# A change to a kernel

A Trainium2 kernel in raw Bass. Each change is traced through the code before it is run; then its result is given, and at the end why.

## The inputs

From the reference program:

~~~python
D_MODEL = 1024
BATCH = 1
SEQ = 256
DEPTH = 1
GRID_W = 64
CTX_LEN = 256
MLSTM_HEADS = 4
MLSTM_DH = 128
MLSTM_W = MLSTM_HEADS * MLSTM_DH
MLSTM_CHUNK = 64
QK_CONV = 3
N_GATES = 4 * MLSTM_HEADS
ATTN_HEADS = 8
KV_HEADS = 2
ATTN_DH = 64
ATTN_W = ATTN_HEADS * ATTN_DH
KV_W = KV_HEADS * ATTN_DH
GQA_GROUP = ATTN_HEADS // KV_HEADS
WINDOW = 128
ATTN_BLOCK = 128
ROPE_BASE = 10000.0
ROPE_AXIS_PAIRS = ATTN_DH // 4
MIX_W = MLSTM_W + ATTN_W
IN_SPLITS = (2 * MLSTM_W, 3 * MLSTM_W, 4 * MLSTM_W, 4 * MLSTM_W + N_GATES,
             4 * MLSTM_W + N_GATES + ATTN_W, 4 * MLSTM_W + N_GATES + ATTN_W + KV_W)
IN_COLS = 4 * MLSTM_W + N_GATES + ATTN_W + 2 * KV_W
D_FF = 2816
FFN_CONV = 3
EPS = 1e-6
DEPTH_2 = 2
N_EVEN = (DEPTH_2 + 1) // 2
N_ODD = DEPTH_2 // 2
CHUNK = 128
Q_BLOCK = 128
RET_HEADS = 8
RET_DK = 64
RET_DV = 64
RET_WIDTH = RET_HEADS * RET_DV
SSD_HEADS = 8
SSD_HEADDIM = 64
SSD_INNER = SSD_HEADS * SSD_HEADDIM
SSD_GROUPS = 2
SSD_STATE = 128
SSD_CONV = 5
def setup_inputs(seed=0):
    out = dict(first_inputs(seed))
    for name, value in second_inputs(seed + 1).items():
        if name != "x":
            out[name + "_2"] = value
    return out
def setup_inputs(seed=0):
    import zlib
    import numpy as np
    out = dict(_drawn_inputs(seed))
    spreads = {}
    factors = {'norm_mix': 8.0,
     'norm_ffn': 6.684,
     'qk_conv_b': 43.503,
     'mlstm_norm': 8.0,
     'attn_sink': 8.0,
     'ffn_conv_b': 8.0,
     'ssd_conv_b_2': 6.353,
     'ssd_d_2': 8.0,
     'ssd_norm_w_2': 7.917,
     'ret_gn_w_2': 8.0,
     'mla_q_norm_w_2': 8.0,
     'mla_kv_norm_w_2': 8.0,
     'final_norm_w_2': 7.741}
    for name, (base, spread) in spreads.items():
        noise = np.random.default_rng([zlib.crc32(name.encode()), seed]).standard_normal(out[name].shape)
        drawn = base * np.exp(spread * noise) if base else spread * noise
        out[name] = jnp.asarray(drawn.astype(out[name].dtype))
    for name, factor in factors.items():
        out[name] = (out[name] * factor).astype(out[name].dtype)
    return out
~~~

## The kernel

This version passes the check below. Parts that the changes do not touch are left out, as marked.

~~~python
from contextlib import ExitStack
import numpy as np
import concourse.bass as bass
from concourse import mybir
from concourse.alu_op_type import AluOpType as ALU
ACT = mybir.ActivationFunctionType
F32 = mybir.dt.float32
F32R = mybir.dt.float32r
AX_X = mybir.AxisListType.X
P = 128
D = 1024
KD = D // P
CTX = LAT = 256
TOK = CTX + LAT
TT = TOK // P
L0, L1 = CTX, TOK
EPS = 1e-6
NEG = -1e30
FF = 2816
KF = FF // P
# ... lines 21 to 25 left out
AHEAD = 2
# ... lines 27 to 29 left out
RH = 8
# ... lines 31 to 37 left out
    after = np.where(s <= t, 0.0, NEG)
# ... lines 39 to 69 left out
class Phase:
    def __init__(self, name, units, width, steps=1, takes=1, parts=1):
        self.name, self.units, self.width = name, units, width
        self.steps, self.takes, self.parts = steps, takes, parts
        self.products = units * takes // parts
    def tiles(self, u):
        return THIRDS[u % 3]
    def width_of(self, u):
        a, b = self.tiles(u)
        return self.width if self.parts == 1 else (b - a) * P
    def steps_after(self, u):
        if self.name in ("va_gates", "vm", "vr"):
            u = u // 2 * 2 + 1
        return self.first_step + (u + 1) * self.steps
def weight_phases():
# ... lines 85 to 92 left out
    out.append(Phase("ka", 2, KD * P))
    out.append(Phase("qa", 4, KD * P))
    out.append(Phase("om", 4, KD * P))
# ... lines 96 to 102 stand in the diff
    out.append(Phase("ckv", 3, KD * P))
    out.append(Phase("cq", 6, KD * P))
    out.append(Phase("uk", 2, 2 * 512, 4, 4))
# ... lines 106 to 115 left out
        f.first_unit, f.first_step, f.first_taken = unit, step, taken
# ... lines 117 to 121 left out
class Chain:
    def __init__(self, engine, sem):
        self.engine, self.sem, self.n = engine, sem, 0
    def then(self, instruction):
        self.n += 1
        instruction.then_inc(self.sem, 1)
        self.engine.wait_ge(self.sem, self.n)
def build(nc, dram, small_at, tables_at, layers=3):
    ph = weight_phases()
# ... lines 131 to 133 left out
    with ExitStack() as stack:
# ... lines 135 to 143 left out
        X = sb("X", [P, KD, TOK])
        small = sb("small", [P, max(b for _, b in small_at.values())])
        fixed = sb("fixed", [P, 3 * P])
        with (nc.sbuf_tensor("cq_hi", [P, 6, LAT], F32R) as cq_hi,
              nc.sbuf_tensor("cq_lo", [P, 6, LAT], F32R) as cq_lo,
              nc.sbuf_tensor("ckv_hi", [P, 2, TOK], F32R) as ckv_hi,
              nc.sbuf_tensor("ckv_lo", [P, 2, TOK], F32R) as ckv_lo):
# ... lines 151 to 156 left out
        std = sb("std", [P, TOK])
        token_std = sb("token_std", [P, TT])
        token_inv = sb("token_inv", [P, TT])
        token_m = sb("token_m", [P, 2, 2 * MH])
        sq_sum = sb("sq_sum", [P, TOK])
        with nc.sbuf_tensor("arena", [P, ARENA], F32) as arena:
            pass
        with (nc.sbuf_tensor("hidden_hi", [P, KF, TOK], F32R) as hidden_hi,
              nc.sbuf_tensor("hidden_lo", [P, KF, TOK], F32R) as hidden_lo):
            pass
        stack.enter_context(nc.sbuf_tensor("arena_end", [P, ARENA], F32))
        with nc.sbuf_tensor("scratch", [P, 2 * KD * TOK], F32) as scratch:
            pass
        h_hi, h_lo = sbr("h_hi", [P, KD, TOK]), sbr("h_lo", [P, KD, TOK])
        work = sb("work", [P, 3, TOK])
        spare = sb("spare", [P, SPARE])
        bank = [stack.enter_context(nc.psum_tensor(f"bank{i}", [P, 512], F32)) for i in range(3)]
# ... lines 174 to 179 left out
        def S(name, *dims):
            a, b = small_at[name]
            v = small[:, a:b]
            if dims:
                return v.rearrange("p (a b) -> p a b", a=dims[0])
            return v
# ... lines 186 to 192 left out
        (C0, room0), (C1, room1), (C2, room2) = (tables(i) for i in range(3))
        ident, ones, halves = (fixed[:, i * P:(i + 1) * P] for i in range(3))
        class Carve:
            def __init__(self, tensor, at=0, limit=ARENA):
                self.tensor, self.at, self.limit = tensor, at, limit
            def __call__(self, *dims):
                n = int(np.prod(dims))
                v = self.tensor[:, self.at:self.at + n]
                self.at += n
                assert self.at <= self.limit, self.at
                if len(dims) == 2:
                    return v.rearrange("p (a b) -> p a b", a=dims[0])
                if len(dims) == 3:
                    return v.rearrange("p (a b c) -> p a b c", a=dims[0], b=dims[1])
                return v
# ... lines 208 to 228 left out
        t1 = c(24, TOK)
        vr, y1 = c(TT, 512), c(8, TOK)
        dt, log_r, nega, decay_tmp = c(TT, 16), c(16), c(16), c(16)
        swap_r = y1[:, 0:4, :].rearrange("p a (b t) -> p (a b) t", b=2)
        conv1 = y1[:, 4:6, :]
# ... lines 234 to 247 stand in the diff
        c = Carve(spare, 0, SPARE)
        ckv, rope_s, kpe, kswap = c(2, TOK), c(4, LAT), c(TOK), c(LAT)
        rope_q = ckv.rearrange("p a (b t) -> p (a b) t", b=2)
        att2.update(peak=c(32), nmax=c(32), total=c(32), q_scale=c(2), q_minus=c(2))
        names = [
# ... lines 253 to 259 left out
            "rows_taken", "ml_bcast", "ml_s", "ml_arg", "ml_e", "ml_p", "ml_num", "ml_h", "ml_sq",
            "ml_sum", "ml_std", "ml_inv", "ml_spread", "ml_gate", "ml_y", "rope_ready",
# ... lines 262 to 268 stand in the diff
        s = {n: sem(n) for n in names}
        full = [sem(f"slot_full{i}") for i in range(SLOTS)]
# ... lines 271 to 285 left out
        def bank_of(t):
            return bank[t % BANKS]
# ... lines 288 to 345 left out
        def _(pe):
# ... lines 347 to 351 left out
            def three(out, w_h, w_l, x_h, x_l, first, last):
                pe.matmul(out, w_h, x_h, start=first, stop=False)
                pe.matmul(out, w_h, x_l, start=False, stop=False)
                return pe.matmul(out, w_l, x_h, start=False, stop=last)
# ... lines 356 to 368 left out
                last.then_inc(s["inverse_spread"], 1)
            def next_h():
# ... lines 371 to 377 stand in the diff
                def unit(u, k0, k1, order):
# ... lines 379 to 385 stand in the diff
                if gate and parts == 1:
                    first = min(BANKS, f.units)
                    for k in range(K):
                        gate(k)
                        for u in range(first):
                            if k == 0:
                                pe.wait_ge(s["split"], f.first_unit + u + 1)
# ... lines 393 to 396 left out
                for u in range(first, f.units):
                    pe.wait_ge(s["split"], f.first_unit + u + 1)
                    k0, k1 = f.tiles(u) if parts > 1 else (0, K)
# ... lines 400 to 410 left out
            def token_linear(name, K=KD, hi=None, lo=None, gate=None, after=None):
                f = ph[name]
                hi, lo = (h_hi, h_lo) if hi is None else (hi, lo)
                pair = 2 if f.steps == 2 else 1
                halves = name == "va_gates"
                for u in range(0, f.units, pair):
                    pe.wait_ge(s["split"], f.first_unit + u + pair)
                    if halves:
                        w_h, w_l = ([part_slot(x, f, k // (K // 2), K // 2)[:, k % (K // 2)] for k in range(K)]
                                    for x in (w_hi, w_lo))
                    elif pair == 2:
                        a, b = ((f.first_unit + u + i) % SLOTS for i in range(2))
                        two = slice(a, b + 1) if b > a else slice(a, None, -a)
                        w_h, w_l = ([x[:, two, 0:f.width].rearrange("p s (k n) -> p k s n", k=K)[:, k]
                                     for k in range(K)] for x in (w_hi, w_lo))
                    else:
                        w_h, w_l = ([part_slot(x, f, u, K)[:, k] for k in range(K)] for x in (w_hi, w_lo))
# ... lines 428 to 514 left out
            def attention(m, a0, heads, q, k, v):
# ... lines 516 to 548 left out
                    if a % 4 == 1 and a > 4:
                        values(a // 4 - 1)
# ... lines 551 to 571 stand in the diff
                    for i in range(TT):
                        for e in range(2):
                            h = 2 * p + e
                            q = probs[h % len(probs)]
                            lat = i >= 2
                            last = pe.matmul(b[64 * e:64 * e + 64, L0 if lat else 0:L1], v[:, i, h * 64:(h + 1) * 64],
# ... lines 578 to 644 stand in the diff
                    for i in range(TT):
                        if i >= 2:
                            pe.wait_ge(s["sd_tt"], i - 1)
                        for j in range(4):
# ... lines 649 to 664 stand in the diff
                    for i in range(TT):
                        last = pe.matmul(bank[6][:, i:i + 1], std[:, i * P:(i + 1) * P], ones[:, 0:1],
                                         start=True, stop=True)
                    last.then_inc(s["lk_sum"], 1)
                if u == 2:
                    pe.wait_ge(s["lk_inv"], 1)
                    for i in range(TT):
                        last = pe.matmul(bank[5][:, i * P:(i + 1) * P], token_inv[:, i:i + 1].to_broadcast([P, P]),
                                         ident, start=True, stop=True)
# ... lines 674 to 680 left out
            def ffn(n, t0, t1):
                feature_sums(t0, t1)
                linear(f"up{n}", t0, t1, gate=next_h())
                linear(f"down{n}", t0, t1, K=KF, hi=hidden_hi, lo=hidden_lo,
                       gate=lambda k: pe.wait_ge(s["hid_done"], KF * n + k + 1))
# ... lines 686 to 697 left out
            pe.wait_ge(s["rope_ready"], 1)
# ... lines 699 to 707 left out
            feature_sums(L0, L1)
            if layers == 1:
# ... lines 710 to 719 stand in the diff
            feature_sums(0, TOK)
            linear("ckv", 0, TOK, gate=next_h())
# ... lines 722 to 724 left out
            for u in range(f.units):
                pe.wait_ge(s["split"], f.first_unit + u + 1)
                w_h, w_l = (part_slot(x, f, u, 2) for x in (w_hi, w_lo))
# ... lines 728 to 748 left out
        def _(act):
            chain = Chain(act, s["scalar_order"])
            norms = [0]
            h_count = [0]
            rounded = [0]
            def round_next():
                q = rounded[0]
                rounded[0] += 1
                f, u = all_units[q]
                loaded(act, f, u)
                if q >= SLOTS:
                    f0, u0 = all_units[q - SLOTS]
                    act.wait_ge(s["steps"], f0.steps_after(u0))
                act.activation(part_slot(w_hi, f, u), raw_slot(f, u), ACT.Copy).then_inc(s["rounded"], 1)
# ... lines 763 to 784 left out
            def round_h(src, t0, t1):
                for k in range(KD):
                    act.wait_ge(s["h_work"], h_count[0] + k + 1)
                    act.activation(h_hi[:, k, t0:t1], src(k)[:, t0:t1], ACT.Copy).then_inc(s["h_round"], 1)
                h_count[0] += KD
# ... lines 790 to 800 left out
            def softplus_part(ready, x):
                act.wait_ge(s["lf_in"], ready)
                chain.then(act.activation(x, x, ACT.Exp))
                act.activation(x, x, ACT.Ln, bias=1.0).then_inc(s["lf_exp"], 1)
# ... lines 805 to 936 left out
            def silu_xbc(u):
                if u == 13:
                    act.wait_ge(s["taken"], ph["in1"].first_taken + 8)
                    act.wait_ge(s["steps"], ph["in1"].first_step + 12)
# ... lines 941 to 943 left out
                if 14 <= u < 22:
                    act.wait_ge(s["taken"], ph["in1"].first_taken + u - 5)
                    act.activation(t1[:, u - 6, :], t1[:, u - 6, :], ACT.Silu).then_inc(s["gn_act"], 1)
                if u >= 16:
                    act.wait_ge(s["taken"], ph["in1"].first_taken + u + 1)
                    act.activation(t1[:, u, :], conv1[:, u % 2, :], ACT.Silu).then_inc(s["conv_act"], 1)
            softplus_part(2, decay_tmp)
            act.activation(nega, S("a_log"), ACT.Exp).then_inc(s["lf_exp"], 1)
            phase("in1", silu_xbc)
            def keep_xs(i):
# ... lines 954 to 969 stand in the diff
                if h >= 3:
                    act.wait_ge(s["rt_sum"], h - 2)
# ... lines 972 to 976 left out
                act.activation(rb[h % 3], C1("far_b", 2), ACT.Exp, scale=bwd).then_inc(s["rt_e"], 1)
            act.wait_ge(s["steps"], ph["vr"].first_step + 8)
# ... lines 979 to 984 stand in the diff
                act.wait_ge(s["sd_arg"], q + 1)
                far = decay_bank(q)[:, L0:L1]
# ... lines 987 to 989 left out
                for i in range(2, TT):
                    part = e[:, 2, (i - 2) * LAT:(i - 1) * LAT]
                    last = act.activation(part, part, ACT.Exp, bias=ngs[:, d, i, h:h + 1])
# ... lines 993 to 1010 stand in the diff
            rms_std(0, TOK)
            round_next()
# ... lines 1013 to 1023 left out
            def key_squares(u):
                if u < 2:
                    act.wait_ge(s["steps"], ph["ckv"].first_step + u + 1)
# ... lines 1027 to 1084 left out
        def _(pool):
            done = [0]
            def lows(stop):
                for q in range(done[0], stop):
                    f, u = all_units[q]
                    pool.wait_ge(s["rounded"], q + 1)
                    pool.tensor_tensor(part_slot(w_lo, f, u), raw_slot(f, u), part_slot(w_hi, f, u).bitcast(F32),
                                       ALU.subtract).then_inc(s["split"], 1)
                done[0] = stop
# ... lines 1094 to 1122 stand in the diff
        def _(dve):
            chain = Chain(dve, s["vector_order"])
            then = chain.then
            norms = [0]
            h_count = [0]
            def copy(out, in_):
                return dve.tensor_scalar(out, in_, 1.0, None, ALU.mult)
            def low(out, x, hi):
                return dve.tensor_tensor(out, x, hi.bitcast(F32), ALU.subtract)
# ... lines 1132 to 1200 left out
                def lower(k):
                    dve.wait_ge(s["h_round"], h_count[0] + k + 1)
                    for a, b, m in sides:
                        last = dve.scalar_tensor_tensor(out=h_lo[:, k, a:b], in0=work[:, k % 3, a:b],
                                                        scalar=mod[:, n % 2, 24 * which + k, m:m + 1],
                                                        in1=h_hi[:, k, a:b].bitcast(F32),
                                                        op0=ALU.add, op1=ALU.subtract)
                    last.then_inc(s["h_split"], 1)
# ... lines 1209 to 1221 left out
            def each_product(name, body, start=0, stop=None):
                f = ph[name]
                takes = int(f.takes)
                for u in range(start, stop or f.units):
                    for i in range(takes):
                        product_in(f, u * takes + i)
                        body(u * takes + i, bank_of(f.first_taken + u * takes + i)).then_inc(s["taken"], 1)
                    carried(f, u)
            def taken(name):
                dve.wait_ge(s["taken"], ph[name].first_taken)
# ... lines 1232 to 1247 left out
            def minus_abs(dst, x):
                dve.scalar_tensor_tensor(out=dst, in0=x, scalar=-1.0, in1=x, op0=ALU.mult, op1=ALU.min)\
                   .then_inc(s["lf_in"], 1)
# ... lines 1251 to 1433 left out
            def mixer1():
# ... lines 1435 to 1454 left out
                lat = t1[:, 0:8, L0:L1]
                cs, sn = (C1(x).unsqueeze(1).to_broadcast([P, KD, LAT]) for x in ("cos", "sin"))
# ... lines 1457 to 1512 stand in the diff
                        dve.wait_ge(s["sd_b"], 2 * h + d + 1)
                        g = decay_bank(2 * h + d)
                        mask = C1("after" if d == 0 else "before", 2)
                        gl = g[:, L0:L1].unsqueeze(1).to_broadcast([P, 2, LAT])
                        gc = g[:, 0:L0].unsqueeze(1).to_broadcast([P, 2, LAT])
# ... lines 1518 to 1542 stand in the diff
                    dve.scalar_tensor_tensor(out=y, in0=t1[:, 16 + p, :], scalar=S("ssd_d")[:, p:p + 1],
                                             in1=bank[5 + p % 2][:, :], op0=ALU.mult, op1=ALU.add)\
# ... lines 1545 to 1585 stand in the diff
                    if p == 2:
                        return copy(kpe[LN:LQ, :], b[LN:LQ, :])
# ... lines 1588 to 1591 left out
                dve.tensor_tensor(std[:, :], work[:, 0, :], work[:, 1, :], ALU.add).then_inc(s["lk_in"], 1)
# ... lines 1593 to 1598 left out
                dve.tensor_tensor(k_lat, k_lat, k_swap, ALU.add).then_inc(s["kpe_in"], 1)
# ... lines 1600 to 1761 left out
    q0, k0, v0, o0, g0, qa0, ka0, va0 = np.split(w0, np.cumsum([m, m, m, m, 16, 512, 128]), axis=1)
# ... lines 1763 to 1812 left out
~~~

## The check

Each version is built for the chip and then run in the instruction-level simulator with its race detector on. The run must end, and the outputs must be finite and agree with the reference within bounds. A version can fail by a data race, a semaphore race, a deadlock, NaN or inf, wrong values, a read of memory that it has not written, or a refusal by the build. The simulator fills memory that was never written with NaN and refuses most reads of bytes that still belong to an earlier tile.

## Change 1, to the kernel above

~~~diff
--- before.py
+++ after.py
@@ -96,7 +96,7 @@
     out.append(Phase("out0", 8, KD * P))
     ffn(0)
     out.append(Phase("in1", 24, KD * P))
-    out.append(Phase("dt", 1, KD * 16, TT, TT))
+    out.append(Phase("dt", 1, KD * 16))
     out.append(Phase("vr", 4, KD * P, 2, 2))
     out.append(Phase("out1", 8, KD * P))
     ffn(1)
@@ -234,14 +234,19 @@
         c = Carve(spare, 0, SPARE)
         xt, dtmp, la, log_dt = c(TT, 512), c(TT, 16), c(TT, 16), c(TT, 16)
         gs, ngs = c(2, TT, RH), c(2, TT, RH)
-        grow = work[:, 0:2, :]
+        v_mean, gn_inv, sq_2 = c(2, 4), c(32), c(512)
+        grow, dt_rows = work[:, 0:2, :], std
         c = Carve(scratch, 0, 8192)
         ra = [c(3, 512) for _ in range(5)]
         rb = [y1[:, 4 + q, :].rearrange("p (a b) -> p a b", a=2) for q in range(3)]
-        ea = [ra[3], ra[4], ra[0], ra[1]]
-        c = Carve(t1.rearrange("p a b -> p (a b)"))
-        eb = [c(3, 512), c(3, 512)]
-        y_sq = vr
+        sq_r = [sq_sum[:, :], work[:, 2, :], sq_2, scratch[:, 0:512]]
+        def rows3(v):
+            return v.rearrange("p (a b) -> p a b", a=3)
+        t1_flat, vr_flat = (v.rearrange("p a b -> p (a b)") for v in (t1, vr))
+        ea = [rows3(v) for v in (t1_flat[:, 0:1536], scratch[:, 6144:7680], scratch[:, 2048:3584],
+                                 t1_flat[:, 3072:4608])]
+        eb = [rows3(v) for v in (t1_flat[:, 1536:3072], vr_flat[:, 0:1536])]
+        sn_sum, sn_one = scratch[:, 3584:4096], scratch[:, 7680:8192]
         c = Carve(arena, 0, limit(2))
         qh, kh, vl = c(LH, LAT), c(LH, TOK), c(TT, 1024)
         att2 = dict(prob=[c(512) for _ in range(3)], turned=[c(4, LAT) for _ in range(4)])
@@ -262,7 +267,7 @@
             "att_s", "att_m", "att_e", "att_p", "att_t", "att_pt", "att_o", "att_y",
             "up_conv", "up_act", "hid_done",
             "swap_done", "log_ready", "rt_sum", "sd_sum", "rt_s", "rt_e", "rt_p", "rt_o", "rt_y",
-            "gn_mid", "gn_inv", "gn_in", "gn_sum", "gn_std", "gn_act", "gn_done", "dt_ready", "dt_log", "sd_t", "sd_tt", "sd_b", "sd_s",
+            "gn_mid", "gn_inv", "gn_in", "gn_sum", "gn_spread", "gn_std", "gn_act", "gn_done", "dt_cols", "dt_ready", "dt_log", "gn_gate", "sd_t", "sd_tt", "sd_b", "sd_s",
             "sd_arg", "sd_e", "sd_p", "sd_o", "sd_y", "sn_in", "sn_sq", "sn_acc", "sn_sum", "sn_std", "sn_inv", "sn_spread",
             "lk_sq", "lk_in", "lk_sum", "lk_std", "lk_inv", "lk_spread", "lk_work", "lk_hi", "lk_done",
             "lq_act", "lq_lo", "lq_in", "lq_sum", "lq_std", "lq_scale", "rope_in", "rope_out", "kpe_in", "kpe_done"]
@@ -371,7 +376,7 @@
                 base = h_ready[0]
                 h_ready[0] += KD
                 return lambda k: pe.wait_ge(s["h_split"], base + k + 1)
-            def linear(name, t0, t1, K=KD, hi=None, lo=None, gate=None, after=None):
+            def linear(name, t0, t1, K=KD, hi=None, lo=None, M=P, gate=None, after=None):
                 f = ph[name]
                 hi, lo = (h_hi, h_lo) if hi is None else (hi, lo)
                 n, parts = t1 - t0, f.parts
@@ -379,7 +384,7 @@
                     w_h, w_l = (part_slot(x, f, u, k1 - k0) for x in (w_hi, w_lo))
                     t = f.first_taken + u // parts
                     for k in order:
-                        last = three(bank_of(t)[:, 0:n], w_h[:, k - k0], w_l[:, k - k0],
+                        last = three(bank_of(t)[0:M, 0:n], w_h[:, k - k0], w_l[:, k - k0],
                                      hi[:, k, t0:t1], lo[:, k, t0:t1], k == 0, k == K - 1)
                     return last
                 first = 0
@@ -551,21 +556,17 @@
                 values(heads // 2 - 1)
             def mixer1():
                 def ret_scores(p):
-                    if p:
-                        pe.wait_ge(s["rt_p"], 2 * p)
-                    for i in range(2):
-                        for e in range(2):
-                            r = slice(64 * e, 64 * e + 64)
-                            pe.matmul(bank[3 * e + i][:, :], t1[r, 4 + p, i * P:(i + 1) * P], t1[r, p, :],
-                                      start=True, stop=True)
-                    for i in range(2, TT):
-                        for e in range(2):
-                            r = slice(64 * e, 64 * e + 64)
-                            last = pe.matmul(bank[3 * e + 2][:, (i - 2) * LAT:(i - 1) * LAT],
-                                             t1[r, 4 + p, i * P:(i + 1) * P], t1[r, p, L0:L1], start=True, stop=True)
-                    last.then_inc(s["rt_s"], 1)
-                def weighted(p, v, ready, taken, out, done, probs):
-                    pe.wait_ge(ready, 2 * p + 2)
+                    for n, j in enumerate((2, 0, 1)):
+                        if p:
+                            pe.wait_ge(s["rt_p"], 3 * p - 2 + n)
+                        for i in ((j,) if j < 2 else (2, 3)):
+                            for e in range(2):
+                                r = slice(64 * e, 64 * e + 64)
+                                out = bank[3 * e + j][:, (i - 2) * LAT:(i - 1) * LAT] if j == 2 else bank[3 * e + j][:, :]
+                                last = pe.matmul(out, t1[r, 4 + p, i * P:(i + 1) * P],
+                                                 t1[r, p, L0:L1] if j == 2 else t1[r, p, :], start=True, stop=True)
+                        last.then_inc(s["rt_s"], 1)
+                def weighted(p, v, taken, out, done, probs):
                     if p >= 2:
                         pe.wait_ge(taken, p - 1)
                     b = bank[out + p % 2]
@@ -578,67 +579,100 @@
                                              q[:, 2, (i - 2) * LAT:(i - 1) * LAT] if lat else q[:, i, :],
                                              start=(i == 0), stop=(i == TT - 1))
                     last.then_inc(done, 1)
+                def ret_weighted(p):
+                    pe.wait_ge(s["rt_p"], 3 * p + 3)
+                    weighted(p, vr, s["rt_y"], 6, s["rt_o"], ra)
+                def ssd_weighted(p):
+                    pe.wait_ge(s["sd_p"], 6 * p + 6)
+                    weighted(p, xt, s["sd_y"], 5, s["sd_o"], ea)
                 def spread(q):
                     h, d = divmod(q, 2)
                     if q >= 3:
                         pe.wait_ge(s["sd_e"], q - 2)
                     pe.matmul(decay_bank(q)[:, :], ident[0:RH, h:h + 1].to_broadcast([RH, P]), grow[0:RH, d, :],
                               start=True, stop=True).then_inc(s["sd_b"], 1)
+                def ssd_scores(g):
+                    for i in range(3):
+                        if g:
+                            pe.wait_ge(s["sd_p"], 10 + i)
+                        if i < 2:
+                            last = pe.matmul(bank[i][:, :], t1[:, 20 + g, i * P:(i + 1) * P], t1[:, 22 + g, :],
+                                             start=True, stop=True)
+                        else:
+                            for n in (2, 3):
+                                last = pe.matmul(bank[2][:, (n - 2) * LAT:(n - 1) * LAT],
+                                                 t1[:, 20 + g, n * P:(n + 1) * P], t1[:, 22 + g, L0:L1],
+                                                 start=True, stop=True)
+                        last.then_inc(s["sd_s"], 1)
+                def group_spread(i):
+                    if i >= 2:
+                        pe.wait_ge(s["gn_done"], i - 1)
+                    for t in range(TT):
+                        n = 2 * (TT * i + t)
+                        for e in range(2):
+                            last = pe.matmul(bank[5 + i % 2][64 * e:64 * e + 64, t * P:(t + 1) * P],
+                                             gn_inv[:, n + e:n + e + 1].to_broadcast([P, 64]), ident,
+                                             start=True, stop=True)
+                    last.then_inc(s["gn_spread"], 1)
                 pe.wait_ge(s["rope_ready"], 2)
                 pe.wait_ge(s["taken"], ph["out1"].first_taken)
+                pe.wait_ge(s["sd_tt"], TT)
+                ret_scores(0)
+                pe.wait_ge(s["cum_taken"], 2)
+                for d in range(2):
+                    for i in range(TT):
+                        last = pe.matmul(bank[6 + d][0:RH, i * P:(i + 1) * P], gs[:, d, i, :], ident,
+                                         start=True, stop=True)
+                last.then_inc(s["rows_ready"], 1)
                 pe.wait_ge(s["rows_taken"], 2)
-                ret_scores(0)
                 for p in range(RH // 2):
                     if p + 1 < RH // 2:
                         ret_scores(p + 1)
-                    weighted(p, vr, s["rt_p"], s["rt_y"], 6, s["rt_o"], ra)
-                spread(0)
-                spread(1)
+                    else:
+                        pe.wait_ge(s["rt_p"], 12)
+                        spread(0)
+                        spread(1)
+                    ret_weighted(p)
+                ssd_scores(0)
                 pe.wait_ge(s["rt_y"], 4)
                 spread(2)
+                pe.wait_ge(s["gn_in"], 4)
                 for i in range(4):
-                    pe.matmul(bank[(0, 1, 2, 5)[i]][:, :], C1("half_mean"), y1[:, i, :], start=True, stop=True)\
-                      .then_inc(s["gn_sum"], 1)
-                for i in range(4):
-                    pe.wait_ge(s["gn_in"], i + 1)
-                    last = pe.matmul(bank[6][32 * i:32 * i + 32, :], C1("half_mean")[:, ::4], y_sq[:, i, :],
-                                     start=True, stop=True)
+                    for t in range(TT):
+                        n = 2 * (TT * i + t)
+                        last = pe.matmul(bank[5][:, n:n + 2], sq_r[i][:, t * P:(t + 1) * P], C1("half_mean")[:, ::64],
+                                         start=True, stop=True)
                 last.then_inc(s["gn_sum"], 1)
                 spread(3)
                 pe.wait_ge(s["gn_inv"], 1)
-                for i in range(4):
-                    pe.matmul(bank[(0, 1, 2, 5)[i]][:, :], halves[32 * i:32 * i + 32, :], std[32 * i:32 * i + 32, :],
-                              start=True, stop=True).then_inc(s["gn_sum"], 1)
+                group_spread(0)
+                group_spread(1)
                 spread(4)
-                pe.wait_ge(s["gn_done"], 1)
-                def ssd_scores(g):
-                    if g:
-                        pe.wait_ge(s["sd_p"], 4)
-                    for i in range(2):
-                        pe.matmul(bank[i][:, :], t1[:, 20 + g, i * P:(i + 1) * P], t1[:, 22 + g, :],
-                                  start=True, stop=True)
-                    for i in range(2, TT):
-                        last = pe.matmul(bank[2][:, (i - 2) * LAT:(i - 1) * LAT],
-                                         t1[:, 20 + g, i * P:(i + 1) * P], t1[:, 22 + g, L0:L1],
-                                         start=True, stop=True)
-                    last.then_inc(s["sd_s"], 1)
-                ssd_scores(0)
-                for p in range(RH // 2):
-                    for q in range(4 * p + 5, min(4 * p + 9, 2 * RH)):
+                group_spread(2)
+                group_spread(3)
+                pe.wait_ge(s["gn_done"], 4)
+                for p in range(3):
+                    for q in range(max(4 * p + 4, 5), 4 * p + 8):
                         spread(q)
-                    weighted(p, xt, s["sd_p"], s["sd_y"], 5, s["sd_o"], ea)
                     if p == 1:
                         ssd_scores(1)
-                pe.wait_ge(s["sn_acc"], 4)
-                for i in range(TT):
-                    last = pe.matmul(bank[5][:, i:i + 1], y_sq[:, 0, i * P:(i + 1) * P], ones[:, 0:1],
-                                     start=True, stop=True)
-                last.then_inc(s["sn_sum"], 1)
-                pe.wait_ge(s["sn_inv"], 1)
-                for i in range(TT):
-                    last = pe.matmul(bank[5][:, i * P:(i + 1) * P], token_inv[:, i:i + 1].to_broadcast([P, P]), ident,
-                                     start=True, stop=True)
-                last.then_inc(s["sn_spread"], 1)
+                    ssd_weighted(p)
+                def rest(k):
+                    if k == 0:
+                        ssd_weighted(3)
+                    if k == 2:
+                        pe.wait_ge(s["sn_acc"], 4)
+                        for i in range(TT):
+                            last = pe.matmul(bank[5][:, i:i + 1], sn_sum[:, i * P:(i + 1) * P], ones[:, 0:1],
+                                             start=True, stop=True)
+                        last.then_inc(s["sn_sum"], 1)
+                    if k == 3:
+                        pe.wait_ge(s["sn_inv"], 1)
+                        for i in range(TT):
+                            last = pe.matmul(bank[5][:, i * P:(i + 1) * P], token_inv[:, i:i + 1].to_broadcast([P, P]),
+                                             ident, start=True, stop=True)
+                        last.then_inc(s["sn_spread"], 1)
+                return rest
             def ssd_prepare(u):
                 if u == 0:
                     pe.wait_ge(s["conv_act"], 8 + 8)
@@ -649,16 +683,14 @@
                             last = pe.transpose(bank[5 + i % 2][:, j * P:(j + 1) * P],
                                                 t1[:, 16 + j, i * P:(i + 1) * P], ident)
                         last.then_inc(s["sd_t"], 1)
+                    pe.wait_ge(s["taken"], ph["vr"].first_taken)
+                    for i in range(TT):
+                        last = pe.matmul(bank[7][:, 16 * i:16 * i + 16], dt_rows[0:16, i * P:(i + 1) * P],
+                                         ident[0:16, 0:16], start=True, stop=True)
+                    last.then_inc(s["dt_cols"], 1)
+                else:
                     pe.wait_ge(s["lf_ready"], 2)
                     cumulate(la, (0, 8), RH, bank[7], C1).then_inc(s["cum_ready"], 1)
-                else:
-                    pe.wait_ge(s["cum_taken"], 2)
-                    pe.wait_ge(s["sd_tt"], TT)
-                    for d in range(2):
-                        for i in range(TT):
-                            last = pe.matmul(bank[5 + d][0:RH, i * P:(i + 1) * P], gs[:, d, i, :], ident,
-                                             start=True, stop=True)
-                    last.then_inc(s["rows_ready"], 1)
             def latent_keys(u):
                 if u == 0:
                     pe.wait_ge(s["lk_in"], 1)
@@ -710,10 +742,14 @@
                 return
             feature_sums(0, TOK)
             linear("in1", 0, TOK, gate=next_h())
-            token_linear("dt")
+            linear("dt", 0, TOK, M=16)
             token_linear("vr", after=ssd_prepare)
-            mixer1()
-            linear("out1", 0, TOK, gate=next_h())
+            ssd_rest = mixer1()
+            split_h = next_h()
+            def out1_gate(k):
+                ssd_rest(k)
+                split_h(k)
+            linear("out1", 0, TOK, gate=out1_gate)
             ffn(1, 0, TOK)
             if layers == 2:
                 return
@@ -954,16 +990,15 @@
                 act.wait_ge(s["sd_t"], i + 1)
                 act.activation(xt[:, i, :], bank[5 + i % 2][:, :], ACT.Copy).then_inc(s["sd_tt"], 1)
             phase("dt")
-            softplus_part(3, dtmp)
-            act.wait_ge(s["dt_ready"], 1)
-            act.activation(log_dt, log_dt, ACT.Ln).then_inc(s["dt_log"], 1)
             def ssd_prepare(u):
                 if u == 1:
                     for i in range(TT):
                         keep_xs(i)
+                    softplus_part(3, dtmp)
+                    act.wait_ge(s["dt_ready"], 1)
+                    act.activation(log_dt, log_dt, ACT.Ln).then_inc(s["dt_log"], 1)
             phase("vr", ssd_prepare)
             act.wait_ge(s["log_ready"], 1)
-            round_next()
             def ret_decays(h):
                 if h >= 5:
                     act.wait_ge(s["rt_o"], (h - 5) // 2 + 1)
@@ -979,6 +1014,7 @@
             act.wait_ge(s["conv_act"], 16)
             for h in range(RH):
                 ret_decays(h)
+            round_next()
             def ssd_decays(q):
                 h, d = divmod(q, 2)
                 e = ea[h % 4] if d == 0 else eb[h % 2]
@@ -993,18 +1029,21 @@
                 last.then_inc(s["sd_e"], 1)
             ssd_decays(0)
             ssd_decays(1)
-            for i in range(4):
-                act.wait_ge(s["gn_mid"], i + 1)
-                act.activation(y_sq[:, i, :], y1[:, i, :], ACT.Square).then_inc(s["gn_in"], 1)
-            act.wait_ge(s["gn_sum"], 5)
-            act.activation(std[:, :], bank[6][:, :], ACT.Sqrt, bias=EPS).then_inc(s["gn_std"], 1)
+            act.wait_ge(s["gn_sum"], 1)
+            act.activation(gn_inv, bank[5][:, 0:32], ACT.Sqrt, bias=EPS).then_inc(s["gn_std"], 1)
             for q in range(2, 2 * RH):
                 ssd_decays(q)
+            def round_y(k):
+                act.wait_ge(s["h_work"], h_count[0] + k + 1)
+                act.activation(h_hi[:, k, :], y1[:, k, :], ACT.Copy).then_inc(s["h_round"], 1)
+            for k in range(4):
+                round_y(k)
             act.wait_ge(s["sn_sum"], 1)
             act.activation(token_std[:, :], bank[5][:, 0:TT], ACT.Sqrt, scale=1.0 / 512, bias=EPS)\
                .then_inc(s["sn_std"], 1)
-            act.wait_ge(s["sd_o"], 4)
-            round_h(lambda k: y1[:, k, :], 0, TOK)
+            for k in range(4, KD):
+                round_y(k)
+            h_count[0] += KD
             act.wait_ge(s["sd_y"], 4)
             silu_cond(2)
             out_and_squares("out1", 0, TOK)
@@ -1094,29 +1133,36 @@
             if layers == 1:
                 lows(len(all_units))
                 return
-            lows(ph["out1"].first_unit + AHEAD + 1)
+            lows(ph["out1"].first_unit + AHEAD)
             for h in range(RH):
                 pool.wait_ge(s["rt_e"], h + 1)
                 near, far = ra[h % 5][:, 0:2, 0:LAT], ra[h % 5][:, 0:2, L0:L1]
                 pool.tensor_tensor(near, near, ra[h % 5][:, 2, :].rearrange("p (a b) -> p a b", a=2), ALU.mult)
                 pool.tensor_tensor(far, far, rb[h % 3], ALU.add).then_inc(s["rt_sum"], 1)
+            pool.wait_ge(s["gn_act"], 8)
+            for p in range(4):
+                pool.wait_ge(s["gn_in"], p + 1)
+                pool.tensor_tensor(y1[:, p, :], y1[:, p, :], t1[:, 8 + p, :], ALU.mult).then_inc(s["gn_gate"], 1)
             def square_sum(i):
                 pool.wait_ge(s["sn_in"], i + 1)
                 y = y1[:, 4 + i, :]
                 if i:
-                    pool.tensor_tensor(y_sq[:, i, :], y, y, ALU.mult).then_inc(s["sn_sq"], 1)
+                    pool.wait_ge(s["sn_acc"], i)
+                    pool.tensor_tensor(sn_one, y, y, ALU.mult).then_inc(s["sn_sq"], 1)
                     pool.wait_ge(s["sn_sq"], i)
-                    pool.wait_ge(s["sn_acc"], i)
-                    pool.tensor_tensor(y_sq[:, 0, :], y_sq[:, 0, :], y_sq[:, i, :], ALU.add).then_inc(s["sn_acc"], 1)
+                    pool.tensor_tensor(sn_sum, sn_sum, sn_one, ALU.add).then_inc(s["sn_acc"], 1)
                 else:
-                    pool.tensor_tensor(y_sq[:, 0, :], y, y, ALU.mult).then_inc(s["sn_acc"], 1)
+                    pool.tensor_tensor(sn_sum, y, y, ALU.mult).then_inc(s["sn_acc"], 1)
             for h in range(RH):
                 pool.wait_ge(s["sd_e"], 2 * h + 2)
                 for i in range(3):
                     last = pool.tensor_tensor(ea[h % 4][:, i, :], ea[h % 4][:, i, :], eb[h % 2][:, i, :], ALU.add)
                 last.then_inc(s["sd_sum"], 1)
-                if h in (4, 6):
-                    square_sum(h // 2 - 2)
+                if h == 1:
+                    lows(ph["out1"].first_unit + AHEAD + 1)
+                if h == 4:
+                    square_sum(0)
+            square_sum(1)
             square_sum(2)
             lows(len(all_units))
         @block.vector
@@ -1457,56 +1503,70 @@
                 dve.tensor_tensor(swap_r, swap_r, sn, ALU.mult)
                 then(dve.tensor_tensor(lat, lat, cs, ALU.mult))
                 dve.tensor_tensor(lat, lat, swap_r, ALU.add).then_inc(s["rope_ready"], 1)
-                each_product("dt", lambda p, b: dve.tensor_tensor(dt[:, p, :], b[:, 0:16], S("dt_bias"), ALU.add))
+                each_product("dt", lambda p, b: copy(dt_rows[0:16, :], b[0:16, :]))
                 taken("vr")
-                minus_abs(dtmp, dt)
-                dve.wait_ge(s["rope_ready"], 2)
                 def keep_vr(p, b):
-                    return copy(vr[:, p % TT, p // TT * 256:(p // TT + 1) * 256], b[:, 0:256])
+                    mean = v_mean[:, p % 2, :]
+                    v3 = b[:, 0:256].rearrange("p (h d) -> p h d", h=4)
+                    then(dve.reduce_sum(mean, v3, AX_X))
+                    then(dve.tensor_scalar(mean, mean, -1.0 / 64, None, ALU.mult))
+                    out = vr[:, p % TT, p // TT * 256:(p // TT + 1) * 256].rearrange("p (h d) -> p h d", h=4)
+                    return dve.tensor_tensor(out, v3, mean.unsqueeze(2).to_broadcast([P, 4, 64]), ALU.add)
                 f = ph["vr"]
                 def vr_products(a, e):
                     for p in range(a, e):
                         product_in(f, p)
                         keep_vr(p, bank_of(f.first_taken + p)).then_inc(s["taken"], 1)
-                vr_products(0, 1)
+                vr_products(0, 4)
+                dve.wait_ge(s["dt_cols"], 1)
+                then(dve.tensor_tensor(dt, bank[7][:, 0:64].rearrange("p (i c) -> p i c", i=TT),
+                                       S("dt_bias").unsqueeze(1).to_broadcast([P, TT, 16]), ALU.add))
+                minus_abs(dtmp, dt)
+                vr_products(4, 5)
                 dve.wait_ge(s["lf_exp"], 4)
                 then(dve.scalar_tensor_tensor(out=dt, in0=dt, scalar=0.0, in1=dtmp, op0=ALU.max, op1=ALU.add))
                 dve.tensor_scalar(log_dt, dt, 1e-37, None, ALU.max).then_inc(s["dt_ready"], 1)
                 dve.scalar_tensor_tensor(out=la, in0=dt, scalar=-1.0,
                                          in1=nega.unsqueeze(1).to_broadcast([P, TT, 16]),
                                          op0=ALU.mult, op1=ALU.mult).then_inc(s["lf_ready"], 1)
-                vr_products(1, 4)
+                vr_products(5, 8)
                 dve.wait_ge(s["cum_ready"], 2)
                 dve.wait_ge(s["dt_log"], 1)
                 cum = bank[7][:, 0:2 * TT * RH].rearrange("p (d i h) -> p d i h", d=2, i=TT)
                 dve.tensor_tensor(ngs, log_dt.rearrange("p i (d h) -> p d i h", d=2), cum, ALU.subtract)
                 copy(gs, cum).then_inc(s["cum_taken"], 1)
-                vr_products(4, 8)
+                taken("out1")
+                dve.wait_ge(s["rope_ready"], 2)
                 dve.wait_ge(s["rows_ready"], 2)
-                copy(grow[0:RH, 0, :], bank[5][0:RH, :])
-                copy(grow[0:RH, 1, :], bank[6][0:RH, :]).then_inc(s["rows_taken"], 1)
-                taken("out1")
+                copy(grow[0:RH, 0, :], bank[6][0:RH, :])
+                copy(grow[0:RH, 1, :], bank[7][0:RH, :]).then_inc(s["rows_taken"], 1)
+                def ret_weigh(p):
+                    for n, j in enumerate((2, 0, 1)):
+                        dve.wait_ge(s["rt_s"], 3 * p + n + 1)
+                        if n:
+                            dve.wait_ge(s["rt_p"], 3 * p + n)
+                        for e in range(2):
+                            a, b = ra[(2 * p + e) % 5], bank[3 * e + j]
+                            dve.wait_ge(s["rt_sum"], 2 * p + e + 1)
+                            if j == 2:
+                                last = dve.scalar_tensor_tensor(
+                                    out=a[:, 2, :].rearrange("p (a b) -> p a b", a=2),
+                                    in0=b[:, :].rearrange("p (a b) -> p a b", a=2), scalar=0.125,
+                                    in1=a[:, 0:2, 0:LAT], op0=ALU.mult, op1=ALU.mult)
+                            else:
+                                last = dve.scalar_tensor_tensor(out=a[:, j, :], in0=b[:, :], scalar=0.125,
+                                                                in1=a[:, j, :], op0=ALU.mult, op1=ALU.mult)
+                        last.then_inc(s["rt_p"], 1)
                 def keep_ret(p):
                     dve.wait_ge(s["rt_o"], p + 1)
                     copy(y1[:, p, :], bank[6 + p % 2][:, :]).then_inc(s["rt_y"], 1)
-                for h in range(RH):
-                    a, b = ra[h % 5], 3 * (h % 2)
-                    dve.wait_ge(s["rt_sum"], h + 1)
-                    dve.wait_ge(s["rt_s"], h // 2 + 1)
-                    then(dve.scalar_tensor_tensor(
-                        out=a[:, 2, :].rearrange("p (a b) -> p a b", a=2),
-                        in0=bank[b + 2][:, :].rearrange("p (a b) -> p a b", a=2), scalar=0.125,
-                        in1=a[:, 0:2, 0:LAT], op0=ALU.mult, op1=ALU.mult))
-                    for i in range(2):
-                        last = dve.scalar_tensor_tensor(out=a[:, i, :], in0=bank[b + i][:, :], scalar=0.125,
-                                                        in1=a[:, i, :], op0=ALU.mult, op1=ALU.mult)
-                    last.then_inc(s["rt_p"], 1)
-                    if h % 2 and h > 1:
-                        keep_ret(h // 2 - 1)
-                keep_ret(3)
+                    dve.wait_ge(s["rt_y"], p + 1)
+                    dve.tensor_tensor(sq_r[p], y1[:, p, :], y1[:, p, :], ALU.mult).then_inc(s["gn_in"], 1)
                 def decay_arguments(h):
                     if h >= 2:
                         dve.wait_ge(s["sd_sum"], h - 1)
+                    if h == 3:
+                        dve.wait_ge(s["gn_gate"], 1)
                     if h >= 4:
                         dve.wait_ge(s["sd_o"], h // 2 - 1)
                     for d, e in ((0, ea[h % 4]), (1, eb[h % 2])):
@@ -1518,25 +1578,13 @@
                         dve.tensor_tensor(e[:, 0:2, 0:L0], gc, mask, ALU.add)
                         dve.tensor_tensor(e[:, 2, :].rearrange("p (a b) -> p a b", a=2), gl, mask, ALU.add)\
                            .then_inc(s["sd_arg"], 1)
-                dve.wait_ge(s["rt_o"], 4)
+                for p in range(4):
+                    ret_weigh(p)
+                    if p:
+                        keep_ret(p - 1)
                 decay_arguments(0)
-                dve.wait_ge(s["rt_y"], 4)
-                for i in range(4):
-                    dve.wait_ge(s["gn_sum"], i + 1)
-                    dve.tensor_tensor(y1[:, i, :], y1[:, i, :], bank[(0, 1, 2, 5)[i]][:, :], ALU.subtract)\
-                       .then_inc(s["gn_mid"], 1)
-                dve.wait_ge(s["gn_std"], 1)
-                dve.reciprocal(std[:, :], std[:, :]).then_inc(s["gn_inv"], 1)
+                keep_ret(3)
                 decay_arguments(1)
-                dve.wait_ge(s["gn_mid"], 4)
-                for i in range(4):
-                    dve.wait_ge(s["gn_sum"], 6 + i)
-                    last = dve.scalar_tensor_tensor(out=y1[:, i, :], in0=bank[(0, 1, 2, 5)[i]][:, :],
-                                                    scalar=S("gn_w")[:, i:i + 1], in1=y1[:, i, :],
-                                                    op0=ALU.mult, op1=ALU.mult)
-                then(last)
-                dve.wait_ge(s["gn_act"], 8)
-                dve.tensor_tensor(y1[:, 0:4, :], y1[:, 0:4, :], t1[:, 8:12, :], ALU.mult).then_inc(s["gn_done"], 1)
                 def gate_ssd(p):
                     dve.wait_ge(s["sd_o"], p + 1)
                     y = y1[:, 4 + p, :]
@@ -1545,41 +1593,58 @@
                        .then_inc(s["sd_y"], 1)
                     dve.wait_ge(s["sd_y"], p + 1)
                     dve.tensor_tensor(y, y, t1[:, 12 + p, :], ALU.mult).then_inc(s["sn_in"], 1)
-                for h in range(RH):
+                def ssd_weigh(h):
                     q = ea[h % 4]
                     dve.wait_ge(s["sd_sum"], h + 1)
-                    dve.wait_ge(s["sd_s"], h // 4 + 1)
                     for i in range(3):
-                        last = dve.tensor_tensor(q[:, i, :], q[:, i, :], bank[i][:, :], ALU.mult)
-                    last.then_inc(s["sd_p"], 1)
-                    if h + 2 < RH:
-                        decay_arguments(h + 2)
-                    if h % 2 and h > 1:
-                        gate_ssd(h // 2 - 1)
+                        dve.wait_ge(s["sd_s"], 3 * (h // 4) + i + 1)
+                        dve.tensor_tensor(q[:, i, :], q[:, i, :], bank[i][:, :], ALU.mult).then_inc(s["sd_p"], 1)
+                def lower(k):
+                    dve.wait_ge(s["h_round"], h_count[0] + k + 1)
+                    low(h_lo[:, k, :], y1[:, k, :], h_hi[:, k, :]).then_inc(s["h_split"], 1)
+                dve.wait_ge(s["gn_std"], 1)
+                dve.reciprocal(gn_inv, gn_inv).then_inc(s["gn_inv"], 1)
+                for i in range(4):
+                    dve.wait_ge(s["gn_spread"], i + 1)
+                    dve.wait_ge(s["gn_gate"], i + 1)
+                    dve.scalar_tensor_tensor(out=y1[:, i, :], in0=bank[5 + i % 2][:, :], scalar=S("gn_w")[:, i:i + 1],
+                                             in1=y1[:, i, :], op0=ALU.mult, op1=ALU.mult).then_inc(s["gn_done"], 1)
+                    if i == 1:
+                        ssd_weigh(0)
+                        decay_arguments(2)
+                dve.wait_ge(s["gn_done"], 4)
                 for k in range(4):
                     dve.nop().then_inc(s["h_work"], 1)
+                for h in range(1, RH):
+                    if h % 2:
+                        if h + 2 < RH:
+                            decay_arguments(h + 2)
+                        if h == RH - 1:
+                            for k in range(4):
+                                lower(k)
+                        ssd_weigh(h)
+                        if h > 1:
+                            gate_ssd(h // 2 - 1)
+                    else:
+                        ssd_weigh(h)
+                        if h + 2 < RH:
+                            decay_arguments(h + 2)
                 gate_ssd(3)
                 y = y1[:, 7, :]
                 dve.wait_ge(s["sn_in"], 4)
-                then(dve.tensor_tensor(y_sq[:, 3, :], y, y, ALU.mult))
+                then(dve.tensor_tensor(std[:, :], y, y, ALU.mult))
                 dve.wait_ge(s["sn_acc"], 3)
-                dve.tensor_tensor(y_sq[:, 0, :], y_sq[:, 0, :], y_sq[:, 3, :], ALU.add).then_inc(s["sn_acc"], 1)
-                def lower(k):
-                    dve.wait_ge(s["h_round"], h_count[0] + k + 1)
-                    low(h_lo[:, k, :], y1[:, k, :], h_hi[:, k, :]).then_inc(s["h_split"], 1)
+                dve.tensor_tensor(sn_sum, sn_sum, std[:, :], ALU.add).then_inc(s["sn_acc"], 1)
                 dve.wait_ge(s["sn_std"], 1)
                 dve.reciprocal(token_inv[:, :], token_std[:, :]).then_inc(s["sn_inv"], 1)
-                lower(0)
-                lower(1)
                 dve.wait_ge(s["sn_spread"], 1)
                 for i in range(4):
                     y = y1[:, 4 + i, :]
                     dve.scalar_tensor_tensor(out=y, in0=y, scalar=S("ssd_norm")[:, i:i + 1],
                                              in1=bank[5][:, :], op0=ALU.mult, op1=ALU.mult).then_inc(s["h_work"], 1)
-                    if i < 2:
-                        lower(2 + i)
-                for k in range(4, KD):
-                    lower(k)
+                    if i:
+                        lower(3 + i)
+                lower(7)
                 h_count[0] += KD
             def mixer2():
                 def keys(p, b):
~~~

### Trace

1. The hunks in order.
 - `dt` becomes `Phase("dt", 1, KD * 16)`: one step, one product instead of four.
 - Buffers: `v_mean`, `gn_inv`, `sq_2` are added in `spare`; `dt_rows = std`; `sq_r` is made of `sq_sum`, `work`, `sq_2` and `scratch`; `ea`, `eb`, `sn_sum`, `sn_one` are carved from `scratch`, `t1`, `vr`; `y_sq` goes.
 - Names: `gn_spread`, `dt_cols`, `gn_gate` added. `linear` gains `M`.
 - PE: scores split into three increments per pair; `group_spread`; rows go to banks 6 and 7; the SSD tail moves into `rest(k)`, called by the out1 gate.
 - ACT: softplus moves into `ssd_prepare(1)`; group std is read from bank 5; `round_y` split 4+4.
 - Pool: gate multiply, `sn_sum`/`sn_one` sums.
 - DVE: mean removal in `keep_vr`, `ret_weigh`, `ssd_weigh`, a reordered tail.

2. Spare space. Per partition xt 2048, dtmp/la/log_dt 192, gs/ngs 128, then 8+32+512: 2920 floats. The second carve of `spare` needs ckv 1024, rope_s 1024, kpe 512, kswap 256: 2816, plus whatever follows. `SPARE` is left out; the printed diff has no change to it. `Carve(spare, 0, SPARE)` asserts. The old first carve was 2368, the second 2816 or more, so `SPARE` is at least 2816; 2920 exceeds that by 104. Other users of `spare` may be in omitted lines. No printed line decides this.

3. Scratch map. `ra` takes 0..7680 (ra0 0-1536, ra1 1536-3072, ra2 3072-4608, ra3 4608-6144, ra4 6144-7680). Heads use `ra[h % 5]`: h5→ra0, h6→ra1, h7→ra2. `ea[0]=t1[0:1536]` is t1 rows 0-2; `eb[0]` rows 3-5; `ea[3]` rows 6-8; `ea[1]=ra4`, `ea[2]=2048..3584`, `sn_sum` 3584..4096, `sn_one` 7680..8192. `eb[1]=vr` 0..1536. `h_hi/h_lo` are in the released scratch region too, each 4096 floats: `scratch` covers 2*8*512=8192, so h_hi is 0..4096 and h_lo 4096..8192.

4. Do `round_y` writes hit live decay tiles? `round_y(k)` for k 0-3 writes scratch 0..2048. `ea[2]` begins at 2048, so k 0-3 is clear of it; `sq_r[3]=scratch[0:512]` was read by the group sums before `gn_done`. `round_y(4..7)` writes 2048..4096, including `sn_sum` at k=7; each waits `h_work`, signalled after `sn_spread`, which follows the sums. `ea[2]`'s last use is head 6, read by `ssd_weighted(3)`, before `gate_ssd(3)`. Closed by `sn_in` and `sn_std`.

5. Does `lower(k)`, k 0-3, writing h_lo 4096..6144, meet `ea[1]` at 6144? No. `lower(4)`..`lower(7)` write 6144..8192, over `ea[1]` (head 5) and `sn_one`. Head 5 was read by `ssd_weighted(2)`, `sd_o` 3, seen by `gate_ssd(2)`. `sn_one` is last read with `sn_acc` 3, waited on by the DVE. These close.

6. `h_work` order: four nops after `dve.wait_ge(s["gn_done"], 4)`. Pool gates finished before `gn_done`. ACT executes `round_y(0..3)` after all `ssd_decays`. DVE `lower` waits `h_round`, placed before `ssd_weigh(7)`. ACT's `ssd_decays(15)` needs `sd_arg` 16, issued by `decay_arguments(7)` at h=5, before. No cycle. Are writes to scratch 0..2048 ordered after the ra0/ra1 reads of `ret_weighted(2)` and `ret_weighted(3)`? `rt_o` 4 precedes `rt_y` 4, so yes.

7. `decay_arguments(0)` writes t1 rows 0-5 (ea0, eb0), and is issued after `ret_weigh(3)`, which waited `rt_s` 12. The last score matmul carries that increment and PE completes in order, so the q/k rows 0-7 are all read. `decay_arguments(1)` writes `ea[1]=ra4` and `eb[1]=vr` after `keep_ret(3)`, which waited `rt_o` 4. `decay_arguments(2)` writes `ea[2]` 2048..3584 (ra1, ra2 tails), also after. `decay_arguments(3)` writes t1 rows 6-8, row 8 being the gate of pair 0: `gn_gate` 1 covers it. After ACT's in-place Silu, row 8 is read only by Pool p=0. Good.

8. Squares. `sq_r[0]=sq_sum`, `sq_r[1]=work[:,2]`, `sq_r[2]=sq_2`, `sq_r[3]=ra0[0:512]`. `keep_ret(3)` writes ra0 after `rt_o` 4; ra0 served heads 0 and 5. ACT `ret_decays` used all tiles before. `work[:,2]` is apart from `grow = work[:,0:2]`. Good.

9. Pool gate versus square. `pool` multiplies `y1[:, p]` after `gn_in` p+1, which follows the square's read. It runs after the eight decay sums, all needed first by DVE. `gn_act` 8 comes from `silu_xbc` units 14-21, before. No loop. `rb` occupies y1 rows 4-6, apart from rows 0-3. `gn_std` then `gn_inv` scaling follows the gate, and the product commutes: y·g·inv·w. The mean is removed from v instead of y: the output is linear in v across tokens with mean over head dims, so y's mean is zero. Equivalent. `C1("half_mean")[:, ::64]` gives columns 0 and 64, means over each half.

10. v mean in `keep_vr`. `b[:,0:256]` as 4 heads of 64, mean written to `v_mean[:, p%2]` 4 wide, negated, added. `then` waits on the mean and the negation. The read of a PSUM bank and no other PSUM input: legal. Pair slot reuse two products later on the same engine, after waits via `then` of the next product; the final add of product p is followed by p+2's reduce. The intervening `then` wait counts `vector_order`, and in-order completion puts p's add earlier; the race detector's view of in-order writes after reads on one engine is the same as elsewhere (`e` tiles).

11. dt. `linear("dt", 0, TOK, M=16)`: `w_h[:, k]` for width KD*16 gives 16 columns; output `[0:16, 0:512]`. ffn's `part_slot(x,f,u,8)` works. `linear` with `gate=None` takes the loop with `first=0`. DVE copies to `dt_rows=std[0:16]`. Is `std` free? Its other uses here, the square in the SSD tail and the latent sums, come later. PE `dt_cols` waits `taken >= vr.first_taken`, which covers it. Bank 7 columns 0:64: is it free of product banks? `cumulate` already used bank 7, and banks 5/6 hold transposes. `cumulate` at u=2 waits `lf_ready` 2, which follows DVE's read of bank 7 columns. Good.

12. Deadlock test in vr: `ssd_prepare(u)` on PE is called after pairs u=0 and u=2. DVE `vr_products(0,4)` needs the first pair only, then `dt_cols`: PE issued. PE's `ssd_prepare(0)` waits `sd_tt` from ACT. Does ACT reach `keep_xs` at `u == 1`? Passing code did. ACT then waits `lf_in` 3, from DVE `minus_abs`, after `dt_cols`. `vr_products(4,5)` needs pair two's products, whose weight rounding may include units ACT rounds after `ssd_prepare(1)`. Units vr 2, 3: rounding runs ahead (AHEAD=2). `phase` body is left out. DVE waits `vr` product 4 before `lf_exp` 4, but ACT's `dt_ready` wait needs DVE past product 4.

13. Count for that. The Pool line `lows(out1.first_unit + AHEAD)` and removal of the early `round_next` suggest that ACT, at unit u, has rounded u+AHEAD. At vr u=1 it has rounded through vr unit 3 if rounding precedes the body, or unit 2 otherwise. The old ACT waited `dt_ready` after phase dt, with DVE having taken product 0 only; `cum_ready` then gated products 4-8. If unit 3 were unrounded at the body of u=1, the second pair would never start: PE needs `split` of vr unit 3, and DVE sits in `vr_products(4, 5)`. If the phase rounds `AHEAD` units ahead before calling the body, it closes. The initial rounding and the slot waits are left out; the added placement is consistent with rounding first.

14. Removed `rt_e` round placement: `round_next` moved after `ret_decays`, and its unit is out1 unit 2; Pool takes it after head 1's sum. PE needs it only in out1. ACT rounding waits an old slot's `steps`, from vr. Closed.

15. Rows: PE waits `rows_taken` 2 after `ret_scores(0)`; banks 0-5 for scores, 6/7 for rows. `decay_bank` is presumably banks 3, 4, 7 (`spread(q)` waits `sd_e` q-2). `spread(0)`, `spread(1)` after `rt_p` 12, so banks 3/4 are free. `spread(2)` on 7 waits `rt_y` 4. But `ret_weighted(3)` writes bank 7 after `spread(0)`, fine. `ssd_scores(0)` writes banks 0-2 after `rt_p` 12. The group sums use bank 5 after `rt_p` 12.

16. `group_spread(0)` overwrites bank 5 after `gn_inv`, so ACT has read it. `group_spread(1)` bank 6: `rt_y` 4. `ssd_weighted(0)` uses bank 5 after `gn_done` 4. `ssd_scores(1)` waits `sd_p` 10+i: head 3 gives 12 total, so part i of head 3 is 10+i. Correct. It precedes `ssd_weighted(1)`, needing `sd_p` 12, met. `spread` to 11 at p=1 needs `sd_e` 9, heads through 4; `decay_arguments(4)` waits `sd_o` 1, from `ssd_weighted(0)`, issued before. At p=2 spread up to 15 needs `sd_e` 13, so arguments of head 6, waiting `sd_o` 2: issued. At p=0 spread to 7 needs `sd_e` 5, head 2. `decay_arguments(2)` follows `gn_spread` 2: issued.

17. DVE order h=1: `decay_arguments(3)` waits `sd_sum` 2 (Pool: `sd_e` 4, fine); at h=4, arguments(6) needs `sd_o` 2: `sd_p` 12, already done. At h=3 arguments(5) comes before `ssd_weigh(3)` and needs `sd_o` 1 and `sd_sum` 4. `eb[1]` is free then. At h=5 arguments(7) waits `sd_o` 2 and writes `ea[3]`, head 3, read by then.

18. Pool `square_sum(0)` after head 4 needs `sn_in` 1: DVE's `gate_ssd(0)` comes at h=3, before which arguments(5) needs `sd_sum` 4 only. Closed. `sn_sum` at 3584..4096 is free of ra2 then. `square_sum(1)` follows head 7's sum.

19. Out1 gate: `rest(2)` waits `sn_acc` 4 after linear's k 0 and 1, in banks up to BANKS. If out1 products use banks 0-4 or more, k=0 writes start after `ssd_weighted(3)`, which waits `sd_p` 24, so banks 0-2 are read; `decay_bank` banks must be read too: `sd_p` 24 follows `sd_sum` 8 and `sd_e` 16. Bank 5: if BANKS is 5, clear, as `bank[5]` serves the latent spread too. Bank 5's `sn_sum` write waits `sn_acc` 4, after `gate_ssd(3)` read bank 6; `gate_ssd(2)` read bank 5 earlier.

20. The forecast leans towards a pass. The riskiest new access is `lower(k)` and `round_y(k)` landing in scratch under live `ea` tiles, closed by the 2048 and 6144 boundaries; the residue is the unseen `SPARE` and `phase` lines.

Verdict before the run: it passes the check (chance of passing: 72 in 100).

### Result

The version deadlocked.

~~~text
DeadlockException: Deadlock detected!
simulate(): machine quiescent with 31 timeline(s) still parked — deadlock:
  core 0 I-10983: parked on SemWait { wait: SyncWait { sync_type: semaphore, id: 187, ant_name: Some("sd_arg"), wait_mode: sem_ge_imm, wait_value: Some(6), wait_reg: None }, receive_overhead_ns: 8 }
  core 0 I-12532: parked on SemWait { wait: SyncWait { sync_type: semaphore, id: 188, ant_name: Some("sd_e"), wait_mode: sem_ge_imm, wait_value: Some(6), wait_reg: None }, receive_overhead_ns: 35 }
[cut]
~~~

## Trying a fix

`sd_arg` 6 is the ACT wait in `ssd_decays(5)`; `sd_e` 6 fits Pool's wait for head 2, whose second increment that activation supplies. The list is cut, so the PE and DVE lines do not show. `sd_arg` 6 comes from `decay_arguments(2)` with d = 1, which waits for `sd_b` 6, that is `spread(5)`. The change puts `decay_arguments(2)` at `i == 1` of the DVE scaling loop, before `gn_done` 3 and 4. On the PE, `spread(5)` opens the loop behind `pe.wait_ge(s["gn_done"], 4)`. Each waits for the other. A repair must issue `spread(5)` without four `gn_done`. Behind `group_spread(3)` it needs only `gn_done` 2 and `sd_e` 3, both available, and the full wait still guards banks 5 and 6 before `ssd_weighted(0)`.

~~~diff
--- before.py
+++ after.py
@@ -651,7 +651,8 @@
                 group_spread(2)
                 group_spread(3)
+                spread(5)
                 pe.wait_ge(s["gn_done"], 4)
                 for p in range(3):
-                    for q in range(max(4 * p + 4, 5), 4 * p + 8):
+                    for q in range(max(4 * p + 4, 6), 4 * p + 8):
                         spread(q)
                     if p == 1:
~~~

With `sd_b` 6 issued, `decay_arguments(2)` ends and the DVE reaches `gn_done` 4. Spreads 6 and 7 then need `sd_e` 4 and 5; the later heads close through `sd_o` 1 and 2. Spreads keep their order and number, so no count moves. The decay bank of `spread(5)` is that of `spread(2)`, likely apart from banks 5 and 6. The remaining risk is a race or wrong value in the tail, which the deadlock kept from running. Chance of passing: 80 in 100.

The patched version passed the check.

The run confirms that `spread(5)` ahead of the full `gn_done` wait ends the deadlock, and the check reported no other fault behind it; the patched version was not run on a chip. The try says that a repair must issue `spread(5)` without four `gn_done`. That is too strict: by the printed waits, `decay_arguments(2)` could also move behind the DVE scaling loop (not run). The patch cures the fault: it moves one spread, adds no wait and gives up nothing of the change. The forecast's remark on the bank of `spread(5)` guesses at `decay_bank`, which is left out. The printed code shows no second place to mend.

## Why change 1 failed

No stream may hold back an increment until the stream that waits for it has gone past that wait. Before the change the DVE issued its single `gn_done` increment ahead of the loop that calls `decay_arguments(2)`. The Trainium skill's page on debugging hangs lists unsatisfiable semaphore waits as a cause of kernel hangs, so a chip would hang too (not run).

The trace in hindsight. Step 16 went wrong: "At p=0 spread to 7 needs `sd_e` 5, head 2. `decay_arguments(2)` follows `gn_spread` 2: issued." Issue was taken for completion. The call's own line `dve.wait_ge(s["sd_b"], 2 * h + d + 1)` was not evaluated for h=2, d=1. The same step uses "`gn_done` 4" as a guard for `ssd_weighted(0)` without asking whether the DVE can reach i=3 first. The loop bound `max(4 * p + 4, 5)` and the `if i == 1:` block were enough to show it.

In step 7, the label "(ra1, ra2 tails)" is wrong for `ra2`: 3072..3584 is its head. The order given there still holds. The second spare carve that step 2 leaves open at "plus whatever follows" goes on in print with 32+32+32+2+2, to 2916 floats; the new carve of 2920 is 4 above that, and `SPARE` itself is left out. The run reached the simulator, so no allocation assertion stopped the build.

To carry over. When a helper call that waits on another engine is placed ahead of increments that its own stream still owes, evaluate every wait in it at the new place. Check that the other engine can issue the increments it waits for before that engine waits, directly or through a third, on the ones still owed.
